# A change to a kernel

A Trainium2 kernel in Tile for eight cores. Each change is traced through the code before it is run; then its result is given, and at the end why.

## The inputs

From the reference program:

~~~python
D_MODEL = 1024
BATCH = 1
SEQ = 512
DEPTH = 2
GRID_W = 64
CTX_LEN = 256
Q_BLOCK = 128
EPS = 1e-6
ROPE_THETA = 10000.0
DA_HEADS = 4
DA_QK_DIM = 64
DA_V_DIM = 2 * DA_QK_DIM
DA_WIDTH = DA_HEADS * DA_V_DIM
GQ_HEADS = 8
GQ_KV_HEADS = 2
GQ_GROUP = GQ_HEADS // GQ_KV_HEADS
GQ_DIM = 128
GQ_WIDTH = GQ_HEADS * GQ_DIM
HY_WIDTH = 512
HY_ORDER = 2
HY_SHORT = 3
HY_EMB = 33
HY_BANDS = (HY_EMB - 1) // 2
HY_FFN = 64
HY_TARGET = 1e-2
HY_FAST_PCT = 0.3
HY_SLOW_PCT = 1.5
HY_MAX_DECAY = math.log(HY_TARGET) / HY_FAST_PCT
HY_MIN_DECAY = math.log(HY_TARGET) / HY_SLOW_PCT
HY_U = (HY_ORDER + 1) * HY_WIDTH
D_MIX = DA_WIDTH + GQ_WIDTH + HY_WIDTH
COL_SIZES = (DA_HEADS * 2 * DA_QK_DIM, DA_HEADS * 2 * DA_QK_DIM, DA_WIDTH, DA_WIDTH,
             GQ_WIDTH, GQ_KV_HEADS * GQ_DIM, GQ_KV_HEADS * GQ_DIM, GQ_WIDTH,
             HY_U, HY_WIDTH)
D_IN = sum(COL_SIZES)
kernel_name = 'hymba_style_diffattn_gqa_hyena_dit'
~~~

## The kernel

This version passes the check below. Parts that the changes do not touch are left out, as marked.

~~~python
import math
import numpy as np
import concourse.bass as bass
import concourse.tile as tile
from concourse import mybir
dt = mybir.dt
F32, BF, F16, F32R = dt.float32, dt.bfloat16, dt.float16, dt.float32r
AF = mybir.ActivationFunctionType
ALU = mybir.AluOpType
AX = mybir.AxisListType
PSUM = bass.MemoryType.PSUM
EPS = 1e-6
HYS = 64.0
GROUPS = [list(range(8))]
LX, LC = 512, 256
def input_shard_spec():
    c8 = ("core_a", "core_b", "hbm")
    return {
        "ada_w": (None, None, c8),
        "ada_b": (None, c8),
        "gq_out_g": (None, c8),
        "hy_bias": (None, c8),
        "hy_out_g": (None, c8),
    }
def _rope_tables(L, head_dim):
    rows = L // 64
    row = np.repeat(np.arange(rows), 64).astype(np.float32)
    col = np.tile(np.arange(64), rows).astype(np.float32)
    ad = head_dim // 2
    inv = (np.float32(10000.0) ** (-np.arange(0, ad, 2, dtype=np.float32) / np.float32(ad))).astype(np.float32)
    ar = row[:, None] * inv[None]
    ac = col[:, None] * inv[None]
    cos = np.concatenate([np.cos(ar), np.cos(ar), np.cos(ac), np.cos(ac)], 1)
    sin = np.concatenate([np.sin(ar), np.sin(ar), np.sin(ac), np.sin(ac)], 1)
    return cos.T.astype(np.float32), sin.T.astype(np.float32)
def _rot(head_dim):
    R = np.zeros((128, 128), np.float32)
    h = head_dim // 4
    for base in range(0, 128, 2 * h):
        for i in range(h):
            R[base + i + h, base + i] = -1.0
            R[base + i, base + i + h] = 1.0
    return R
# ... lines 44 to 54 stand in the diff
    f = np.linspace(1e-4, 15, 16, dtype=np.float32)[None]
    a = (f * w).astype(np.float32)
    return np.concatenate([t, np.cos(a), -np.sin(a)], -1).astype(np.float32).T
def _decay(L):
    t = np.linspace(0.0, 1.0, L, dtype=np.float32)[:, None]
    lo = math.log(1e-2) / 1.5
    hi = math.log(1e-2) / 0.3
    d = np.linspace(lo, hi, 512, dtype=np.float32)
    return np.exp(-t * np.abs(d)[None]).astype(np.float32)
def kernel(tc, ins, outs):
    nc = tc.nc
    V, S, T, G = nc.vector, nc.scalar, nc.tensor, nc.gpsimd
    out = outs[0]
    pid = nc.partition_id()
    half = pid % 2
    head = pid // 2
    grp = pid // 4
    def f32(ap):
        return ap.bitcast(F32)
# ... lines 74 to 81 stand in the diff
    d_cst = nc.inline_tensor(np.ascontiguousarray(cst), name="k_cst")
    d_id16 = nc.inline_tensor(ident.astype(np.float16), name="k_id16")
    d_idb = nc.inline_tensor(ident.astype(ml_dtypes.bfloat16), name="k_idb")
    d_rg = nc.inline_tensor(np.ascontiguousarray(np.stack([cosg, sing], 1)), name="k_rg")
# ... lines 86 to 92 stand in the diff
    with ExitStack() as es:
        P1 = es.enter_context(tc.tile_pool(name="one", bufs=1))
        P2 = es.enter_context(tc.tile_pool(name="two", bufs=2))
        P4 = es.enter_context(tc.tile_pool(name="four", bufs=4))
        PM = es.enter_context(tc.tile_pool(name="pm", bufs=4, space=PSUM))
        PS = es.enter_context(tc.tile_pool(name="ps2", bufs=2, space=PSUM))
        def mm(shape=(128, 512), d=F32, name="mm"):
            return PM.tile(list(shape), d, tag="mm", name=name)
        def s2(shape=(128, 1024), d=F32, name="s2"):
            return PS.tile(list(shape), d, tag="s2", name=name)
        stgs, R = [], {}
        def staging(name, items):
            n = 0
            for nm, cnt in items:
                R[nm] = (len(stgs), n)
                n += cnt
# ... lines 109 to 118 stand in the diff
            eng.dma_start(out=stgs[g][0][r:r + n, c0:c1], in_=src)
        def col(name, i=0, n=1, p=slice(0, 128)):
            g, r = R[name]
            return stgs[g][2][p, r + i:r + i + n]
        idb = P1.tile([128, 128], BF, name="idb")
        ld(nc.sync, "c", 8, ins["c"][:, :].rearrange("o (k p) -> (o k) p", p=128))
        ld(nc.scalar, "cc", 8, ins["c_ctx"][:].rearrange("(k p) -> k p", p=128))
        ld(nc.scalar, "ada_b", 6, ins["ada_b"][:, :].rearrange("l (j p) -> (l j) p", p=128))
        nc.sync.dma_start(out=idb[:], in_=d_idb[:, :])
        ld(nc.scalar, "norm_g", 16, ins["norm_g"][:, :].rearrange("l (j p) -> (l j) p", p=128))
        xin = [P1.tile([128, 2, 1024], BF, tag=t, name="xin_" + t) for t in ("hck", "PtG", "rd")]
        adw = [P1.tile([128, 8, 384], BF, tag="hxk", name="adw0")]
        nc.sync.dma_start(out=adw[0][:], in_=ins["ada_w"][0].rearrange("(k p) c -> p k c", p=128))
        nc.sync.dma_start(out=xin[0][:], in_=ins["ctx"][0].rearrange("(t p) c -> p t c", p=128))
        for i in range(2):
            nc.sync.dma_start(out=xin[1 + i][:], in_=ins["x"][0, 256 * i:256 * i + 256, :].rearrange("(t p) c -> p t c", p=128))
        cst_t = P1.tile([128, 384], F32R, name="cst")
        nc.scalar.dma_start(out=f32(cst_t[:]), in_=d_cst[:, :])
        identr, rotg, rotd = (cst_t[:, 128 * i:128 * i + 128] for i in range(3))
# ... lines 138 to 144 stand in the diff
        ld(nc.gpsimd, "sub_g", 2, ins["da_subln_g"][:, :])
        ld(nc.gpsimd, "final_g", 8, ins["final_g"][:].rearrange("(j p) -> j p", p=128))
        sw_ = ins["hy_short_w"][:, :, :].rearrange("l j c -> (l j) c")
        sb_ = ins["hy_short_b"][:, :]
        ld(nc.gpsimd, "wA", 6, sw_[:, bass.ds(pid * 64 + 512, 64)], 0, 64)
        ld(nc.gpsimd, "wA", 6, sw_[:, bass.ds(pid * 64, 64)], 64, 128)
        ld(nc.gpsimd, "wB", 6, sw_[:, bass.ds(pid * 64 + 1024, 64)], 0, 64)
        ld(nc.gpsimd, "bA", 2, sb_[:, bass.ds(pid * 64 + 512, 64)], 0, 64)
        ld(nc.gpsimd, "bA", 2, sb_[:, bass.ds(pid * 64, 64)], 64, 128)
        ld(nc.gpsimd, "bB", 2, sb_[:, bass.ds(pid * 64 + 1024, 64)], 0, 64)
        ld(nc.gpsimd, "ho_g", 2, ins["hy_out_g"][:, :], 64, 128)
        def const(name, val, d):
            t = P1.tile([128, 128], d, name=name)
            V.memset(f32(t[:]) if d == F32R else t[:], val)
            return t
# ... lines 160 to 167 stand in the diff
        def load_win(l, names):
            w = ins["w_in"][l].rearrange("(k p) c -> p k c", p=128)
            offs = {"kg": [grp * 128 + 3072], "qg": [pid * 128 + 2048], "gg": [pid * 128 + 3584],
                    "ka": [head * 128 + 512], "qa": [head * 128], "ga": [head * 128 + 1536],
                    "v": [grp * 128 + 3328, head * 128 + 1024],
                    "hA": [pid * 64 + 5120, pid * 64 + 4608], "hB": [pid * 64 + 5632, pid * 64 + 6144]}
            for nm in names:
                n = 256 if nm == "v" else 128
                pool = P2 if nm in ("kg", "ka", "v") else P1
                t = pool.tile([128, 8, n], BF, tag="w_" + nm, name=f"w_{nm}{l}")
                W[nm, l] = t
                o = offs[nm]
                step = n // len(o)
                for i, off in enumerate(o):
                    dsy(out=t[:, :, step * i:step * i + step], in_=w[:, :, bass.ds(off, step)])
        def load_wout(l):
            w = ins["w_out"][l]
            a = P1.tile([128, 8, 1024], BF, tag="wo_a", name=f"wo_a{l}")
            b = P1.tile([128, 8, 1024], BF, tag="wo_b", name=f"wo_b{l}")
            W["wo", l] = (b, a)
# ... lines 188 to 230 stand in the diff
            T.transpose(pt[:, 0:n], t[:, :], idb[0:n, 0:n])
            c = P1.tile([128, n], F32, name=f"cols{i}")
            V.tensor_copy(out=c[:], in_=pt[:, 0:n])
            stgs[i][2] = c
        to_cols(0)
        NLE = "natural_log_exp_and_others"
        S.preload_act_table_set(NLE)
        sth = P1.tile([128, 16], F32, name="sth")
        V.tensor_scalar(out=sth[:], in0=col("c", 0, 16), scalar1=-80.0, scalar2=None, op0=ALU.max)
        S.activation(sth[:], sth[:], AF.Exp, scale=-1.0)
        V.tensor_scalar(out=sth[:], in0=sth[:], scalar1=1.0, scalar2=None, op0=ALU.add)
        V.reciprocal(sth[:], sth[:])
        sil = P1.tile([128, 16], F32, name="sil")
        V.tensor_tensor(out=sil[:], in0=sth[:], in1=col("c", 0, 16), op=ALU.mult)
        silb = P1.tile([128, 2, 16], F16, name="silb")
        V.tensor_copy(out=silb[:, 0], in_=sil[:])
# ... lines 247 to 271 stand in the diff
        for g, tiles in ((0, [(0, 0), (0, 1)]), (1, [(1, 0), (1, 1), (2, 0), (2, 1)])):
# ... lines 273 to 285 stand in the diff
        for k in range(8):
            px = mm((128, 256), F32, "pxc")
            for t in range(2):
                T.matmul(px[:, 128 * t:128 * t + 128], lhsT=xn[0][:, t, 128 * k:128 * k + 128], rhs=identr, start=True, stop=True)
            if k % 2:
                V.tensor_scalar(out=hck[:, k], in0=px[:], scalar1=A1[:, k, 1:2], scalar2=SH[:, k, 1:2], op0=ALU.mult, op1=ALU.add)
            else:
                S.activation(hck[:, k], px[:], AF.Identity, scale=A1[:, k, 1:2], bias=SH[:, k, 1:2])
        for k in range(8):
            px = mm((128, 512), F32, "pxx")
            for t in range(4):
                T.matmul(px[:, 128 * t:128 * t + 128], lhsT=xn[1][:, t, 128 * k:128 * k + 128], rhs=identr, start=True, stop=True)
            if k % 2:
# ... lines 299 to 304 stand in the diff
        hg = P1.tile([128, 6], F32, name="hg")
        V.tensor_scalar(out=hg[:, 0:2], in0=col("go_g", 0, 2), scalar1=0.5, scalar2=None, op0=ALU.mult)
        for l in range(2):
            li = 0.8 - 0.6 * math.exp(-0.3 * l)
# ... lines 309 to 344 stand in the diff
            f, nat = (HCM if ctx else HXM)[l]
            w = 16 if ctx else 32
            def get(k):
                a = f(k)
                return a[:, :, bass.ds(half * w, w)] if qhalf else a
            return get
        def proj(w, get, n):
            p = mm((128, 512), F32, "pj")
            for k in range(8):
                T.matmul(p[:, 0:n], lhsT=w[:, k, :], rhs=get(k), start=(k == 0), stop=(k == 7))
            return p
        def gate_of(p, n, tag, pr=slice(0, 128)):
            th = P1.tile([128, 512], F32, tag="th", name="th")
            EPL["th"] = S.activation(th[pr, 0:n], p[pr, 0:n], AF.Tanh, scale=0.5)
            g = P1.tile([128, n], F16, tag=f"{tag}{n}", name=tag)
            V.scalar_tensor_tensor(out=g[pr], in0=th[pr, 0:n], scalar=1.0, in1=p[pr, 0:n], op0=ALU.add, op1=ALU.mult)
            return g, th
        def short_conv(l, p, nm, np_, n, ctx):
            wn, bn = ("wA", "bA") if nm == "hA" else ("wB", "bB")
            pr = slice(0, np_)
            taps = [col(wn, 3 * l + j, 1, pr) for j in range(3)]
            d = P1.tile([np_, n], F32, tag=f"c{nm}{n}", name=f"c{nm}")
            S.activation(d[:], p[pr, 0:n], AF.Identity, bias=col(bn, l, 1, pr), scale=taps[1])
            V.scalar_tensor_tensor(out=d[:, 1:n], in0=p[pr, 0:n - 1], scalar=taps[0], in1=d[:, 1:n], op0=ALU.mult, op1=ALU.add)
            V.scalar_tensor_tensor(out=d[:, 0:n - 1], in0=p[pr, 1:n], scalar=taps[2], in1=d[:, 0:n - 1], op0=ALU.mult, op1=ALU.add)
            return d
        def gates(l, ctx):
            n = LC if ctx else LX
            full, hq = mv(l, ctx), mv(l, ctx, True)
            p = proj(W["gg", l], full, n)
            gG, _ = gate_of(p, n, "gG")
            p = proj(W["ga", l], hq, n // 2)
            gA, _ = gate_of(p, n // 2, "gA")
            p = proj(W["hB", l], full, n)
            gH, th = gate_of(p, n, "gH", slice(64, 128))
            cB = short_conv(l, p, "hB", 64, n, ctx)
            p = proj(W["hA", l], full, n)
            cA = short_conv(l, p, "hA", 128, n, ctx)
            ut = P1.tile([64, n], F16, tag=f"ut{n}", name="ut")
            V.tensor_tensor(out=ut[:], in0=cA[0:64, :], in1=cB[:], op=ALU.mult)
            ST[l, ctx] = dict(gG=gG, gA=gA, gH=gH, cA=cA, ut=ut, n=n)
            return th
# ... lines 387 to 395 stand in the diff
            t = P1.tile([128, 512], F32, tag="lnt", name="lnt")
            n = int(np.prod(dst.shape[1:]))
            S.activation(t[:, 0:n], src, AF.Ln, bias=e[:, i:i + 1], scale=scale)
            S.activation(dst, t[:, 0:n], AF.Exp, scale=-0.5)
        def rope_to(qn, n, rot, cos, sin, dsts):
            pr_ = mm((128, 512), F32, "pr")
            T.matmul(pr_[:, 0:n], lhsT=rot, rhs=qn[:, 0:n], start=True, stop=True)
            t1 = P1.tile([128, 512], F32, tag="t1", name="t1")
            t2 = P1.tile([128, 512], F32, tag="t2", name="t2")
            sh = (lambda a: a) if len(cos.shape) == 2 else (lambda a: a.rearrange("p (r j) -> p r j", r=8))
            V.tensor_tensor(out=sh(t1[:, 0:n]), in0=sh(f32(qn[:, 0:n])), in1=cos, op=ALU.mult)
            V.tensor_tensor(out=sh(t2[:, 0:n]), in0=sh(pr_[:, 0:n]), in1=sin, op=ALU.mult)
            for d, sl in dsts:
                V.tensor_tensor(out=d, in0=t1[sl, 0:n], in1=t2[sl, 0:n], op=ALU.add)
        KV = {}
        def alloc_kv(l):
            KV[l] = (P2.tile([128, 768], F32R, tag="kgT", name=f"kgT{l}"),
                     P2.tile([128, 768], F32R, tag="kaT", name=f"kaT{l}"),
                     P2.tile([128, 6, 256], F16, tag="vsb", name=f"vsb{l}"))
        def keys(l, ctx):
            n = LC if ctx else LX
            b = 512 if ctx else 0
            kgT, kaT, vsb = KV[l]
# ... lines 419 to 425 left out
            rs = P1.tile([128, 512], F32, tag="rsk", name="rsk")
# ... lines 427 to 471 left out
        def queries_a(l, ctx):
            n = (LC if ctx else LX) // 2
            p = proj(W["qa", l], mv(l, ctx, True), n)
            if ctx:
                S.mul(q0[0:64, 256:384], p[0:64, 0:n], 0.125)
                S.mul(q1[64:128, 256:384], p[64:128, 0:n], 0.125)
            else:
                qn = P2.tile([128, 512], F32R, tag="qn", name="qna")
                S.mul(qn[:, 0:n], p[:, 0:n], 0.125)
                c, s = (rd[:, i].rearrange("p (r f) -> p r f", r=8)[:, :, bass.ds(half * 32, 32)] for i in range(2))
                rope_to(qn, n, rotd, c, s, [(q0[0:64, 0:256], slice(0, 64)), (q1[64:128, 0:256], slice(64, 128))])
        neglam = []
        def lambdas():
            lp = P1.tile([128, 2, 2, 64], F32, tag="th", name="lp")
            lv = lamb[:, :, :].rearrange("p (l i t) c -> p l i t c", l=2, i=2)
# ... lines 487 to 492 left out
            S.activation(le[:], ls[:], AF.Exp, bias=z[:])
            for l in range(2):
                li = 0.8 - 0.6 * math.exp(-0.3 * l)
                t = P1.tile([128, 1], F32, name=f"nlam{l}")
                V.tensor_tensor(out=t[:], in0=le[:, 2 * l + 1:2 * l + 2], in1=le[:, 2 * l:2 * l + 1], op=ALU.subtract)
                V.tensor_scalar(out=t[:], in0=t[:], scalar1=-li, scalar2=None, op0=ALU.add)
                neglam.append(t)
        HF = {}
# ... lines 501 to 518 stand in the diff
            pn = mm((128, 64), F32, "pn")
            for st in range(nt):
# ... lines 521 to 551 stand in the diff
        def exchange(recv, send):
            with tc.collective(replica_groups=GROUPS, shared_outs=[recv], sems=1) as cc:
                inc = cc.remote_dma_broadcast_einops(recv, send, remote_sem=cc.sems[0], rearrange="R p S f -> S p R f")
                cc.wait_inc(cc.sems[0], inc, acquire=[recv])
        def slabs(ctx):
            if ctx:
                s = P1.tile([128, 8, 144], F16, tag="snd_g", name="snd_c")
                r = P1.tile([128, 8, 144], F16, tag="rcv_g", name="rcv_c")
                return [(t[:, :, 0:64], t[:, :, 64:80], t[:, :, 80:144]) for t in (s, r)], (s, r)
            o = []
            for t in ("snd", "rcv"):
                o.append((P1.tile([128, 8, 128], F16, tag=t + "_h", name=t + "_h")[:], P1.tile([128, 8, 32], F16, tag=t + "_a", name=t + "_a")[:],
                          P1.tile([128, 8, 128], F16, tag=t + "_g", name=t + "_g")[:]))
# ... lines 565 to 567 left out
        def hyena(l, ctx, snd):
# ... lines 569 to 572 left out
            D = dc if ctx else dx
            H = HF[l, ctx]
# ... lines 575 to 577 left out
            us = P1.tile([128, 4, 64], F16, tag="us", name="us")
# ... lines 579 to 585 left out
            t1, t2 = tt[:, 0], tt[:, 1]
# ... lines 587 to 595 left out
            zh = P1.tile([128, 512], F32, tag="zh", name="zh")
# ... lines 597 to 635 left out
        def gq_attn(l, ctx, snd):
            st_ = ST[l, ctx]
            n, qT, sc = st_["n"], st_["qT"], st_["sclq"]
            kgT, _, vsb = KV[l]
# ... lines 640 to 656 left out
        def da_attn(l, ctx, snd):
            st_ = ST[l, ctx]
            n = st_["n"] // 2
            _, kaT, vsb = KV[l]
# ... lines 661 to 663 left out
            Pt = P1.tile([128, 6, 256], F16, tag="PtD", name="PtD")
            for t in range(n // 128):
                sl = slice(b0 + 128 * t, b0 + 128 * t + 128)
                Pa, ma = softmax_rows(q0[:, sl], kaT, c0, c1, None, "a")
                Pb, mb = softmax_rows(q1[:, sl], kaT, c0, c1, None, "b")
                V.tensor_tensor(out=mb[:, 1:2], in0=mb[:, 3:4], in1=neglam[l][:], op=ALU.mult)
                V.tensor_scalar(out=Pa[:, 0:nk], in0=Pa[:, 0:nk], scalar1=ma[:, 3:4], scalar2=None, op0=ALU.mult)
                V.scalar_tensor_tensor(out=Pa[:, 0:nk], in0=Pb[:, 0:nk], scalar=mb[:, 1:2], in1=Pa[:, 0:nk], op0=ALU.mult, op1=ALU.add)
                to_keys(Pa, Pt, t, nk)
            nj = nk // 128
            O = mm((128, 512), F32, "Oa")
            for j in range(nj):
                T.matmul(O[:, 0:n], lhsT=vsb[:, c0 // 128 + j, 128:256], rhs=Pt[:, j, 0:n], start=(j == 0), stop=(j == nj - 1))
            sq = P2.tile([128, 512], F32R, tag="sqk", name="sqd")
            S.activation(sq[:, 0:n], O[:, 0:n], AF.Square)
            pm_ = mm((128, 512), F32, "pmd")
# ... lines 680 to 686 stand in the diff
            pm_ = mm((128, 96), F32, "pst")
            for r in range(8):
                T.matmul(pm_[:, 0:w], lhsT=s1024[:], rhs=rcv[:, r, w:2 * w].bitcast(BF), start=(r == 0), stop=(r == 7))
            rs = P1.tile([128, 64], F32, tag="rst" + nm, name="rst")
            rsq(rs[:, 0:w], pm_[:, 0:w], i, scale)
            return rs
        def out_ha(l, ctx, rh, ra):
# ... lines 694 to 696 left out
            rs = rms_scale(rh, w, 2, "h", 2.0)
            mh = P1.tile([128, 4, 64], F16, tag="mh", name="mh")
            rv = rh.rearrange("p (i t) f -> p i t f", t=2)
            for t in range(2):
                pr = slice(64 * t, 64 * t + 64)
                V.tensor_tensor(out=mh[pr, :, 0:w], in0=rv[pr, :, t, 0:w], in1=rs[pr, 0:w].unsqueeze(1).to_broadcast([64, 4, w]), op=ALU.mult)
            py = mm((128, 8, w), F32, "pyr")
            for j in range(8):
                for i in range(4):
                    T.matmul(py[:, j], lhsT=b[:, 4 + i, 128 * j:128 * j + 128], rhs=mh[:, i, 0:w], start=(i == 0), stop=False)
                for h in range(4):
                    T.matmul(py[:, j], lhsT=b[:, h, 128 * j:128 * j + 128], rhs=ra[:, 2 * h:2 * h + 2, :], start=False, stop=(h == 3))
            t = P1.tile([128, 8, 64], F32, tag="yg", name="yg")
# ... lines 710 to 712 left out
        def out_g(l, ctx, rg_):
# ... lines 714 to 716 left out
            rs = rms_scale(rg_, w, 0, "g")
            gs = P1.tile([128, 8, 64], F32, tag="hxt", name="gs")
            V.tensor_tensor(out=gs[:, :, 0:w], in0=rs[:, 0:w].unsqueeze(1).to_broadcast([128, 8, w]),
                            in1=adall[l][2][:, :, int(ctx):int(ctx) + 1].to_broadcast([128, 8, w]), op=ALU.mult)
            t = P1.tile([128, 8, 64], F32, tag="yg", name="yg2")
# ... lines 722 to 729 left out
        def norm_own(ctx):
            w = 32 if ctx else 64
            xs = xT[:, :, 64:96] if ctx else xT[:, :, 0:64]
            sq = P1.tile([128, 8, 64], F32R, tag="zh", name="sqx")
# ... lines 734 to 739 left out
            rs = P1.tile([128, 64], F32, tag="rsx", name="rsx")
            rsq(rs[:, 0:w], pm_[:, 0:w])
            return xs, rs[:, 0:w].unsqueeze(1).to_broadcast([128, 8, w]), w
        def next_h(ctx):
            A1, SH, _ = adall[1]
            i = int(ctx)
            xs, rb, w = norm_own(ctx)
            t = P1.tile([128, 8, 64], F32, tag="hxt", name="hxt")
            V.tensor_tensor(out=t[:, :, 0:w], in0=xs, in1=A1[:, :, i:i + 1].to_broadcast([128, 8, w]), op=ALU.mult)
            V.tensor_tensor(out=t[:, :, 0:w], in0=t[:, :, 0:w], in1=rb, op=ALU.mult)
            hl = P1.tile([128, 8, w], F16, tag=f"hl{i}", name=f"hl{i}")
            V.tensor_tensor(out=hl[:], in0=t[:, :, 0:w], in1=SH[:, :, i:i + 1].to_broadcast([128, 8, w]), op=ALU.add)
            h = P1.tile([128, 8, 8, w], F16, tag="hc" if ctx else "wo_a", name=f"hall{i}")
            with tc.collective(replica_groups=GROUPS, shared_outs=[h[:]], sems=1) as cc:
                inc = cc.remote_dma_broadcast_einops(h[:].rearrange("p r k f -> p r (k f)"), hl[:].rearrange("p k f -> p (k f)"), remote_sem=cc.sems[0], repeat="R p f -> S p R f")
                cc.wait_inc(cc.sems[0], inc, acquire=[h[:]])
            nat = P1.tile([128, 8, 8 * w], F16, tag="hck" if ctx else "hxk", name=f"hnat{i}")
            for kk in range(2):
                V.tensor_copy(out=nat[:, 4 * kk:4 * kk + 4, :].rearrange("p k (r f) -> p k r f", r=8), in_=h[:].rearrange("p r k f -> p k r f")[:, 4 * kk:4 * kk + 4])
            (HCM if ctx else HXM)[1] = (lambda k: h[:, :, k, :], nat)
        xT = P1.tile([128, 8, 96], F32, name="xT")
        for kk in range(2):
            px = mm((128, 4, 96), BF, "px")
# ... lines 763 to 769 stand in the diff
        alloc_kv(0)
        keys(0, True)
        queries_g(0, True)
        queries_a(0, True)
        lambdas()
        make_filter(0, True)
        (sc, rc), (sct, rct) = slabs(True)
        gq_attn(0, True, sc[2])
# ... lines 778 to 788 stand in the diff
        da_attn(0, False, sx[1])
        exchange(rx[1], sx[1])
        out_ha(0, True, rc[0], rc[1])
        out_g(0, True, rc[2])
        next_h(True)
        load_win(1, ("kg", "ka", "v"))
        gq_attn(0, False, sx[2])
# ... lines 796 to 802 stand in the diff
        keys(1, True)
        th = gates(1, False)
        phase(1, th)
        keys(1, False)
        queries_g(1, False)
        queries_a(1, False)
        load_wout(1)
# ... lines 810 to 818 left out
        xs, rb, w = norm_own(False)
        t = P1.tile([128, 8, 64], F32, tag="hxt", name="xft")
        V.tensor_tensor(out=t[:], in0=xs, in1=col("final_g", 0, 8).unsqueeze(2).to_broadcast([128, 8, 64]), op=ALU.mult)
        ob = P1.tile([128, 8, 64], BF, tag="hl0", name="ob")
        V.tensor_tensor(out=ob[:], in0=t[:], in1=rb, op=ALU.mult)
        pf = mm((64, 8, 128), BF, "pf")
        for k in range(8):
            T.transpose(pf[:, k, :], ob[:, k, :], idb[:, :])
        orow = P1.tile([64, 1024], BF, tag="yg", name="orow")
        V.tensor_copy(out=orow[:], in_=pf[:].rearrange("p k c -> p (k c)"))
        ev = P1.tile([64, 8, 1024], BF, tag="wo_b", name="ev")
        with tc.collective(replica_groups=GROUPS, shared_outs=[ev[:]], sems=1) as cc:
            inc = cc.remote_dma_broadcast_einops(ev[:], orow[:], remote_sem=cc.sems[0], repeat="R p f -> S p R f")
            cc.wait_inc(cc.sems[0], inc, acquire=[ev[:]])
        nc.sync.dma_start(out=out[0].rearrange("(r p) c -> p r c", p=64), in_=ev[:])
~~~

## The check

Each version is built for the chip and then run in the instruction-level simulator with its race detector on. The run must end, and the outputs must be finite and agree with the reference within bounds. A version can fail by a data race, a semaphore race, a deadlock, NaN or inf, wrong values, a read of memory that it has not written, or a refusal by the build. The simulator fills memory that was never written with NaN and refuses most reads of bytes that still belong to an earlier tile. Tile gives a tile its slot at its first write; tiles of one tag take their slots in the order in which the code first writes them, while other ready work may be reordered; a deadlock over slots is found when the kernel is built.

## Change 1, to the kernel above

~~~diff
--- before.py
+++ after.py
@@ -44,11 +44,12 @@
 def _dft(L):
     k = np.arange(L, dtype=np.float64)
     s = np.arange(L, dtype=np.float64)
-    ang = np.pi * np.mod((2 * s[:, None] + 1) * (2 * k[None] + 1), 8 * L) / (4 * L)
-    th = np.pi * (2 * k + 1) / (2 * L)
-    cw = np.cos(th / 2).reshape(L // 128, 128).T
-    sw = np.sin(th / 2).reshape(L // 128, 128).T
-    return np.cos(ang).astype(np.float16), np.sin(ang).astype(np.float16), cw.astype(np.float32), sw.astype(np.float32)
+    odd = 2 * k[None] + 1
+    ang = np.pi * np.mod((2 * s[:, None] + 1) * odd, 8 * L) / (4 * L)
+    an0 = np.pi * np.mod(s[:, None] * odd, 4 * L) / (2 * L)
+    def tab(f, a):
+        return f(a).astype(np.float16).reshape(L // 128, 128, L).transpose(1, 0, 2).reshape(128, -1)
+    return np.cos(ang).astype(np.float16), np.sin(ang).astype(np.float16), np.concatenate([tab(np.cos, an0), tab(np.sin, an0)], 1)
 def _zfeat(L):
     t = np.linspace(0.0, 1.0, L, dtype=np.float32)[:, None]
     w = (2.0 * math.pi * np.arange(L, dtype=np.float32)[:, None] / L).astype(np.float32)
@@ -74,8 +75,8 @@
     cosg, sing = _rope_tables(LX, 128)
     cosd1, sind1 = _rope_tables(LX, 64)
     cosd, sind = np.concatenate([cosd1, cosd1], 0), np.concatenate([sind1, sind1], 0)
-    C2x, S2x, cwx, swx = _dft(512)
-    C2c, S2c, cwc, swc = _dft(256)
+    C2x, S2x, Fx = _dft(512)
+    C2c, S2c, Fc = _dft(256)
     import ml_dtypes
     ident = np.eye(128, dtype=np.float32)
     cst = np.concatenate([ident, _rot(128), _rot(64)], 1)
@@ -86,7 +87,7 @@
     d_rd = nc.inline_tensor(np.ascontiguousarray(np.stack([cosd, sind], 1)), name="k_rd")
     d_dx = nc.inline_tensor(np.ascontiguousarray(np.stack([C2x, S2x], 0)), name="k_dx")
     d_dc = nc.inline_tensor(np.ascontiguousarray(np.stack([C2c, S2c], 0)), name="k_dc")
-    d_tw = nc.inline_tensor(np.ascontiguousarray(np.concatenate([cwx, swx, cwc, swc], 1)), name="k_tw")
+    d_f = nc.inline_tensor(np.ascontiguousarray(np.concatenate([Fx, Fc], 1)), name="k_f")
     d_z = nc.inline_tensor(np.ascontiguousarray(np.concatenate([_zfeat(512), _zfeat(256)], 1)), name="k_z")
     d_dec = nc.inline_tensor(np.ascontiguousarray(np.concatenate([_decay(512), _decay(256)], 0)), name="k_dec")
     from contextlib import ExitStack
@@ -109,10 +110,10 @@
             t = P1.tile([n, 128], BF, name=name)
             stgs.append([t, n, None])
             return t
-        stA = staging("stgA", (("c", 8), ("cc", 8), ("ada_b", 6), ("norm_g", 16)))
+        stA = staging("stgA", (("c", 8), ("cc", 8), ("ada_b", 6), ("norm_g", 16),
+                               ("b1", 1), ("b2", 1), ("b3", 1), ("fr", 1)))
         stB = staging("stgB", (("final_g", 8), ("q_g", 2), ("k_g", 2), ("go_g", 2), ("sub_g", 2),
-                               ("wA", 6), ("bA", 2), ("wB", 6), ("bB", 2), ("ho_g", 2),
-                               ("b1", 1), ("b2", 1), ("b3", 1), ("fr", 1)))
+                               ("wA", 6), ("bA", 2), ("wB", 6), ("bB", 2), ("ho_g", 2)))
         V.memset(stB[:], 0.0)
         def ld(eng, name, n, src, c0=0, c1=128):
             g, r = R[name]
@@ -138,7 +139,7 @@
         id16 = P1.tile([128, 128], F16, name="id16")
         nc.scalar.dma_start(out=id16[:], in_=d_id16[:, :])
         for nm, key in (("b1", "hy_b1"), ("b2", "hy_b2"), ("b3", "hy_b3"), ("fr", "hy_freq")):
-            ld(nc.gpsimd, nm, 1, ins[key][:, :].rearrange("(o l) i -> o (l i)", o=1))
+            ld(nc.scalar, nm, 1, ins[key][:, :].rearrange("(o l) i -> o (l i)", o=1))
         ld(nc.gpsimd, "q_g", 2, ins["gq_q_g"][:, :])
         ld(nc.gpsimd, "k_g", 2, ins["gq_k_g"][:, :])
         ld(nc.gpsimd, "go_g", 2, ins["gq_out_g"][:, :])
@@ -160,8 +161,8 @@
         o128 = const("o128", 1.0 / 128, F32R)
         o1024 = const("o1024", 1.0 / 1024, F32R)
         s1024 = const("s1024", 1.0 / 1024, BF)
-        eps3 = P1.tile([128, 3], F32, name="eps3")
-        for i, e in enumerate((EPS, EPS * 128, EPS / (HYS * HYS))):
+        eps3 = P1.tile([128, 5], F32, name="eps3")
+        for i, e in enumerate((EPS, EPS * 128, EPS / (HYS * HYS), EPS * LX * LX, EPS * LC * LC)):
             V.memset(eps3[:, i:i + 1], e)
         W = {}
         dsy = nc.sync.dma_start
@@ -188,43 +189,15 @@
             dsy(out=b[:, 0:4], in_=w[0:512, :].rearrange("(k p) c -> p k c", p=128))
             dsy(out=b[:, 4:8], in_=w[1536:2048, :].rearrange("(k p) c -> p k c", p=128))
             dsy(out=a[:], in_=w[512:1536, :].rearrange("(k p) c -> p k c", p=128))
-        adw.append([P1.tile([128, 8, 128], BF, tag=t, name="adw1" + t) for t in ("snd_h", "rcv_h", "snd_g")])
-        for j in range(3):
-            dsy(out=adw[1][j][:], in_=ins["ada_w"][1, :, 128 * j:128 * j + 128].rearrange("(k p) c -> p k c", p=128))
-        load_win(0, ("gg", "ga", "hB", "hA"))
-        zt = P2.tile([33, 768], F32, tag="vsb", name="zt")
-        dsy(out=zt[:], in_=d_z[:, :])
+        zt = P1.tile([33, 96], F32, name="zt")
+        dsy(out=zt[:, 0:64], in_=d_z[:, bass.ds(pid * 64, 64)])
+        dsy(out=zt[:, 64:96], in_=d_z[:, bass.ds(pid * 32 + 512, 32)])
         w1b = P1.tile([33, 2, 64], BF, name="w1b")
         dsy(out=w1b[:], in_=ins["hy_w1"][:, :, :].rearrange("l i j -> i l j"))
         w2b = P1.tile([128, 64], BF, name="w2b")
         dsy(out=w2b[:], in_=ins["hy_w2"][:, :, :].rearrange("l i j -> (l i) j"))
         w3b = P1.tile([128, 64], BF, name="w3b")
         dsy(out=w3b[:], in_=ins["hy_w3"][:, :, :].rearrange("l i j -> (l i) j"))
-        w4b = P1.tile([128, 2, 64], BF, name="w4b")
-        dsy(out=w4b[:], in_=ins["hy_w4"][:, :, :].rearrange("l i (d c) -> (l i) d c", d=2)[:, :, bass.ds(pid * 64, 64)])
-        dec = P1.tile([128, 6, 64], F32, name="dec")
-        dsy(out=dec[:], in_=d_dec[:, :].rearrange("(s p) c -> p s c", p=128)[:, :, bass.ds(pid * 64, 64)])
-        tw = P1.tile([128, 12], F32, name="tw")
-        dsy(out=tw[:], in_=d_tw[:, :])
-        skb = P1.tile([128, 2, 64], BF, name="skb")
-        dsy(out=skb[:], in_=ins["hy_bias"][:, :].rearrange("(o l) c -> o l c", o=1).to_broadcast([128, 2, 64]))
-        lamb = P1.tile([128, 8, 64], BF, tag="hl0", name="lamb")
-        dsy(out=lamb[:], in_=ins["da_lambda"][:, :, :].rearrange("(o l) i c -> o (l i) c", o=1).to_broadcast([128, 8, 64]))
-        load_win(0, ("kg", "qg"))
-        dx = P1.tile([128, 2, 4, 512], F16, name="dx")
-        for i in range(2):
-            dsy(out=dx[:, i], in_=d_dx[i].rearrange("(s p) f -> p s f", p=128))
-        dc = P1.tile([128, 2, 2, 256], F16, name="dc")
-        for i in range(2):
-            dsy(out=dc[:, i], in_=d_dc[i].rearrange("(s p) f -> p s f", p=128))
-        rg = P1.tile([128, 2, 512], F32, name="rg")
-        dsy(out=rg[:], in_=d_rg[:, :, :])
-        load_win(0, ("ka", "v", "qa"))
-        rd = P1.tile([128, 2, 512], F32, name="rd")
-        dsy(out=rd[:], in_=d_rd[:, :, :])
-        xr = P1.tile([96, 1024], BF, tag="hxt", name="xr")
-        dsy(out=xr[0:64, :], in_=ins["x"][0, bass.ds(pid * 64, 64), :])
-        dsy(out=xr[64:96, :], in_=ins["ctx"][0, bass.ds(pid * 32, 32), :])
         def to_cols(i):
             t, n, _ = stgs[i]
             pt = mm((128, 128), BF, "pt")
@@ -247,25 +220,59 @@
         V.tensor_tensor(out=silb[:, 1], in0=sil[:], in1=silb[:, 0], op=ALU.subtract)
         silv = silb[:, :, :].rearrange("p h (c k) -> p k h c", c=2)
         adall = {}
-        def ada(l):
+        def ada(l, pay=None):
             ap_ = mm((128, 3, 4), F32, "ap_")
             for j in range(3):
                 for k in range(8):
                     T.matmul(ap_[:, j, :].rearrange("p (h c) -> p h c", h=2), lhsT=adw[0][:, k, 128 * j:128 * j + 128] if l == 0 else adw[1][j][:, k], rhs=silv[:, k], start=(k == 0), stop=(k == 7))
             a1 = P1.tile([128, 3, 4], F32, name=f"a1_{l}")
             V.tensor_copy(out=a1[:], in_=ap_[:])
-            mine = P1.tile([128, 3, 2], F32, name=f"adm{l}")
-            V.tensor_tensor(out=mine[:], in0=a1[:, :, 0:2], in1=a1[:, :, 2:4], op=ALU.add)
-            V.scalar_tensor_tensor(out=mine[:], in0=mine[:], scalar=1.0, in1=col("ada_b", 3 * l, 3).unsqueeze(2).to_broadcast([128, 3, 2]), op0=ALU.mult, op1=ALU.add)
-            every = P1.tile([128, 8, 6], F32, name=f"ade{l}")
+            F = 6 if pay is None else 54
+            if pay is None:
+                pay = P1.tile([128, 6], F32, name=f"adm{l}")
+            mine = pay[:, 0:6].rearrange("p (j c) -> p j c", c=2)
+            V.tensor_tensor(out=mine, in0=a1[:, :, 0:2], in1=a1[:, :, 2:4], op=ALU.add)
+            V.scalar_tensor_tensor(out=mine, in0=mine, scalar=1.0, in1=col("ada_b", 3 * l, 3).unsqueeze(2).to_broadcast([128, 3, 2]), op0=ALU.mult, op1=ALU.add)
+            if l == 0:
+                adw.append([P1.tile([128, 8, 128], BF, tag=t, name="adw1" + t) for t in ("snd_h", "rcv_h", "snd_g")])
+                V.tensor_copy(out=adw[1][0][:, 0, 0:6], in_=pay[:, 0:6])
+            every = P1.tile([128, 8, F], F32, tag="yg" if l else "ade0", name=f"ade{l}")
             with tc.collective(replica_groups=GROUPS, shared_outs=[every[:]], sems=1) as cc:
-                inc = cc.remote_dma_broadcast_einops(every[:], mine[:].rearrange("p j c -> p (j c)"), remote_sem=cc.sems[0], repeat="R p f -> S p R f")
+                inc = cc.remote_dma_broadcast_einops(every[:], pay[:], remote_sem=cc.sems[0], repeat="R p f -> S p R f")
                 cc.wait_inc(cc.sems[0], inc, acquire=[every[:]])
-            av = every[:, :, :].rearrange("p r (j c) -> p (r j) c", c=2)
+            av = P1.tile([128, 24, 2], F32, name=f"av{l}")
+            V.tensor_copy(out=av[:].rearrange("p (r j) c -> p r (j c)", r=8), in_=every[:, :, 0:6])
             n1 = P1.tile([128, 8, 2], F32, name=f"n1_{l}")
             V.scalar_tensor_tensor(out=n1[:], in0=av[:, 8:16, :], scalar=1.0, in1=col("norm_g", 8 * l, 8).unsqueeze(2).to_broadcast([128, 8, 2]), op0=ALU.add, op1=ALU.mult)
             adall[l] = (n1, av[:, 0:8], av[:, 16:24])
+            return every
         ada(0)
+        for j in range(3):
+            dsy(out=adw[1][j][:], in_=ins["ada_w"][1, :, 128 * j:128 * j + 128].rearrange("(k p) c -> p k c", p=128))
+        load_win(0, ("gg", "ga", "hB", "hA"))
+        w4b = P1.tile([128, 2, 64], BF, name="w4b")
+        dsy(out=w4b[:], in_=ins["hy_w4"][:, :, :].rearrange("l i (d c) -> (l i) d c", d=2)[:, :, bass.ds(pid * 64, 64)])
+        dec = P1.tile([128, 6, 64], F32, name="dec")
+        dsy(out=dec[:], in_=d_dec[:, :].rearrange("(s p) c -> p s c", p=128)[:, :, bass.ds(pid * 64, 64)])
+        skb = P1.tile([128, 2, 64], BF, name="skb")
+        dsy(out=skb[:], in_=ins["hy_bias"][:, :].rearrange("(o l) c -> o l c", o=1).to_broadcast([128, 2, 64]))
+        lamb = P1.tile([128, 8, 64], BF, tag="hl0", name="lamb")
+        dsy(out=lamb[:], in_=ins["da_lambda"][:, :, :].rearrange("(o l) i c -> o (l i) c", o=1).to_broadcast([128, 8, 64]))
+        load_win(0, ("kg", "qg"))
+        dx = P1.tile([128, 2, 4, 512], F16, name="dx")
+        for i in range(2):
+            dsy(out=dx[:, i], in_=d_dx[i].rearrange("(s p) f -> p s f", p=128))
+        dc = P1.tile([128, 2, 2, 256], F16, name="dc")
+        for i in range(2):
+            dsy(out=dc[:, i], in_=d_dc[i].rearrange("(s p) f -> p s f", p=128))
+        rg = P1.tile([128, 2, 512], F32, name="rg")
+        dsy(out=rg[:], in_=d_rg[:, :, :])
+        load_win(0, ("ka", "v", "qa"))
+        rd = P1.tile([128, 2, 512], F32, name="rd")
+        dsy(out=rd[:], in_=d_rd[:, :, :])
+        xr = P1.tile([96, 1024], BF, tag="hxt", name="xr")
+        dsy(out=xr[0:64, :], in_=ins["x"][0, bass.ds(pid * 64, 64), :])
+        dsy(out=xr[64:96, :], in_=ins["ctx"][0, bass.ds(pid * 32, 32), :])
         hxk = P1.tile([128, 8, 512], F16, tag="hxk", name="hxk0")
         hck = P1.tile([128, 8, 256], F16, tag="hck", name="hck0")
         xn = {0: P1.tile([128, 2, 1024], F32R, tag="wo_b", name="xnc"), 1: P1.tile([128, 4, 1024], F32R, tag="wo_a", name="xnx")}
@@ -273,13 +280,19 @@
             nt = len(tiles)
             ss = P1.tile([128, nt], F32, name=f"ss{g}")
             for i, (a, b) in enumerate(tiles):
-                jk = P1.tile([128, 1024], BF, tag="rsk", name="junk")
-                S.activation(jk[:], xin[a][:, b], AF.Square, accum_out=ss[:, i:i + 1])
+                jk = P1.tile([128, 1024], BF, tag="rsk" if i % 2 else "th", name="junk")
+                if g and i % 2:
+                    V.scalar_tensor_tensor(out=jk[:], in0=xin[a][:, b], scalar=1.0, in1=xin[a][:, b], op0=ALU.mult, op1=ALU.mult, accum_out=ss[:, i:i + 1])
+                else:
+                    S.activation(jk[:], xin[a][:, b], AF.Square, accum_out=ss[:, i:i + 1])
             rs = P1.tile([128, nt], F32, name=f"rs0_{g}")
             S.activation(ss[:], ss[:], AF.Ln, scale=1.0 / 1024, bias=eps3[:, 0:1])
             last_exp = S.activation(rs[:], ss[:], AF.Exp, scale=-0.5)
             for i, (a, b) in enumerate(tiles):
-                V.tensor_scalar(out=xn[g][:, i], in0=xin[a][:, b], scalar1=rs[:, i:i + 1], scalar2=None, op0=ALU.mult)
+                if g and i == 3:
+                    S.activation(xn[g][:, i], xin[a][:, b], AF.Identity, scale=rs[:, i:i + 1])
+                else:
+                    V.tensor_scalar(out=xn[g][:, i], in0=xin[a][:, b], scalar1=rs[:, i:i + 1], scalar2=None, op0=ALU.mult)
         with tc.issue_after(last_exp.ins):
             S.preload_act_table_set("silu_and_others")
         A1, SH, _ = adall[0]
@@ -299,6 +312,8 @@
                 V.tensor_scalar(out=hxk[:, k], in0=px[:], scalar1=A1[:, k, 0:1], scalar2=SH[:, k, 0:1], op0=ALU.mult, op1=ALU.add)
             else:
                 S.activation(hxk[:, k], px[:], AF.Identity, scale=A1[:, k, 0:1], bias=SH[:, k, 0:1])
+        ftab = P1.tile([128, 5120], F16, tag="wo_a", name="ftab")
+        dsy(out=ftab[:], in_=d_f[:, :])
         HXM = {0: (lambda k: hxk[:, k, :].rearrange("p (r f) -> p r f", r=8), hxk)}
         HCM = {0: (lambda k: hck[:, k, :].rearrange("p (r f) -> p r f", r=8), hck)}
         to_cols(1)
@@ -309,36 +324,36 @@
             V.tensor_scalar(out=hg[:, 2 + l:3 + l], in0=col("sub_g", l), scalar1=0.5 * (1.0 - li), scalar2=None, op0=ALU.mult)
         V.tensor_scalar(out=hg[:, 4:6], in0=col("ho_g", 0, 2), scalar1=0.5, scalar2=None, op0=ALU.mult)
         w1f = P1.tile([33, 128], F32, tag="mh", name="w1f")
-        G.tensor_copy(out=w1f[:], in_=w1b[:].rearrange("p l j -> p (l j)"))
+        V.tensor_copy(out=w1f[:], in_=w1b[:].rearrange("p l j -> p (l j)"))
         wbd = []
         for i, wb in enumerate((w2b, w3b)):
             t = P1.tile([128, 128], F32, tag=("snd_a", "rcv_a")[i], name=f"wbd{i}")
             G.memset(t[:], 0.0)
             for l in range(2):
-                G.tensor_copy(out=t[64 * l:64 * l + 64, 64 * l:64 * l + 64], in_=wb[64 * l:64 * l + 64, :])
+                V.tensor_copy(out=t[64 * l:64 * l + 64, 64 * l:64 * l + 64], in_=wb[64 * l:64 * l + 64, :])
             wbd.append(t)
         MAGIC = 1.5 * 2.0 ** 23
-        h3 = P1.tile([128, 768], F16, name="h3")
+        pay = P1.tile([128, 54], F32, name="pay")
         hin = None
         for i in range(3):
-            a = P2.tile([128, 768], F32, tag="kgT", name="mlp_a")
-            kk = P2.tile([128, 768], F32, tag="kgT", name="mlp_k")
-            for b, e in ((0, 512), (512, 768)):
-                p = mm((128, 512), F32, "pmlp")
-                if i == 0:
-                    T.matmul(p[:, 0:e - b], lhsT=w1f[:], rhs=zt[:, b:e], start=True, stop=True)
-                else:
-                    T.matmul(p[:, 0:e - b], lhsT=wbd[i - 1][:], rhs=hin[:, b:e], start=True, stop=True)
-                V.tensor_scalar(out=a[:, b:e], in0=p[:, 0:e - b], scalar1=col(f"b{i + 1}"), scalar2=col("fr"), op0=ALU.add, op1=ALU.mult)
+            a = P1.tile([128, 96], F32, tag="mlpa", name=f"mlp_a{i}")
+            kk = P1.tile([128, 96], F32, tag="mlpk", name=f"mlp_k{i}")
+            p = mm((128, 96), F32, "pmlp")
+            T.matmul(p[:], lhsT=(w1f if i == 0 else wbd[i - 1])[:], rhs=(zt if i == 0 else hin)[:], start=True, stop=True)
+            V.tensor_scalar(out=a[:], in0=p[:], scalar1=col(f"b{i + 1}"), scalar2=col("fr"), op0=ALU.add, op1=ALU.mult)
             V.tensor_scalar(out=kk[:], in0=a[:], scalar1=1.0 / (2 * math.pi), scalar2=MAGIC, op0=ALU.mult, op1=ALU.add)
             V.tensor_scalar(out=kk[:], in0=kk[:], scalar1=MAGIC, scalar2=-2 * math.pi, op0=ALU.subtract, op1=ALU.mult)
             V.tensor_tensor(out=a[:], in0=a[:], in1=kk[:], op=ALU.add)
             V.tensor_scalar(out=a[:], in0=a[:], scalar1=3.1415925, scalar2=-3.1415925, op0=ALU.min, op1=ALU.max)
             if i < 2:
-                hin = P2.tile([128, 768], F32, tag="kaT", name="mlp_h")
+                hin = P1.tile([128, 96], F32, tag="mlph", name=f"mlp_h{i}")
                 S.activation(hin[:], a[:], AF.Sin)
             else:
-                S.activation(h3[:], a[:], AF.Sin)
+                S.activation(pay[:, 6:54].bitcast(F16), a[:], AF.Sin)
+        evp = ada(1, pay)
+        h3 = P1.tile([128, 768], F16, name="h3")
+        for b, e, o in ((0, 64, 0), (64, 96, 512)):
+            V.tensor_copy(out=h3[:, o:o + 8 * (e - b)].rearrange("p (r f) -> p r f", r=8), in_=evp[:, :, 6:54].bitcast(F16)[:, :, b:e])
         EPL = {}
         ST = {}
         def mv(l, ctx, qhalf=False):
@@ -387,9 +402,9 @@
         def phase(l, th):
             with tc.issue_after(EPL["th"].ins):
                 S.preload_act_table_set(NLE)
-            e = P1.tile([128, 3], F32, name=f"epl{l}")
-            V.scalar_tensor_tensor(out=e[64:128], in0=th[64:128, 0:3], scalar=0.0, in1=eps3[64:128], op0=ALU.mult, op1=ALU.add)
-            V.scalar_tensor_tensor(out=e[0:64], in0=th[64:128, 0:3], scalar=0.0, in1=eps3[0:64], op0=ALU.mult, op1=ALU.add)
+            e = P1.tile([128, 5], F32, name=f"epl{l}")
+            V.scalar_tensor_tensor(out=e[64:128], in0=th[64:128, 0:5], scalar=0.0, in1=eps3[64:128], op0=ALU.mult, op1=ALU.add)
+            V.scalar_tensor_tensor(out=e[0:64], in0=th[64:128, 0:5], scalar=0.0, in1=eps3[0:64], op0=ALU.mult, op1=ALU.add)
             EPL["e"] = e
         def rsq(dst, src, i=0, scale=1.0):
             e = EPL["e"]
@@ -501,18 +516,16 @@
         def make_filter(l, ctx):
             nt = 2 if ctx else 4
             p0 = 512 if ctx else 0
-            D = dc if ctx else dx
-            two = 8 if ctx else 0
-            cw = tw[:, two:two + nt].unsqueeze(2).to_broadcast([128, nt, 64])
-            sw = tw[:, two + nt:two + 2 * nt].unsqueeze(2).to_broadcast([128, nt, 64])
+            L = 128 * nt
+            o = 4096 if ctx else 0
+            F = ftab[:, o:o + 2 * nt * L].rearrange("p (i s f) -> p i s f", i=2, s=nt)
             ph = mm((128, nt, 2, 64), F32, "ph")
             for st in range(nt):
                 T.matmul(ph[:, st], lhsT=h3[64 * l:64 * l + 64, p0 + 128 * st:p0 + 128 * st + 128], rhs=w4b[64 * l:64 * l + 64], start=True, stop=True)
             hf = P1.tile([128, 4, 2, 64], F32, tag="t1", name="hf")
             hf = hf[:, 0:nt]
             so = 4 if ctx else 0
-            for dd in range(2):
-                V.tensor_tensor(out=hf[:, :, dd], in0=ph[:, :, dd], in1=dec[:, so:so + nt], op=ALU.mult)
+            V.tensor_tensor(out=hf, in0=ph[:], in1=dec[:, so:so + nt].unsqueeze(2).to_broadcast([128, nt, 2, 64]), op=ALU.mult)
             V.memset(hf[0:1, 0, 1, :], 0.0)
             sq = P2.tile([128, 4, 2, 64], F32R, tag="sqk", name="hfsq")
             S.activation(sq[:, 0:nt], hf, AF.Square)
@@ -521,31 +534,19 @@
                 for dd in range(2):
                     T.matmul(pn[:], lhsT=o1024[:], rhs=sq[:, st, dd], start=(st == 0 and dd == 0), stop=(st == nt - 1 and dd == 1))
             rq = P1.tile([128, 64], F32, tag="hfrs", name="hfrs")
-            rsq(rq[:], pn[:], 0, 1024.0)
-            ad = P1.tile([128, 4, 2, 64], F16, tag="us", name="hfad")
-            G.tensor_tensor(out=ad[:, 0:nt, 0], in0=hf[:, :, 0], in1=hf[:, :, 1], op=ALU.add)
-            G.tensor_tensor(out=ad[:, 0:nt, 1], in0=hf[:, :, 0], in1=hf[:, :, 1], op=ALU.subtract)
-            ps = []
+            rsq(rq[:], pn[:], 4 if ctx else 3, 1024.0 * L * L)
+            V.tensor_tensor(out=hf, in0=hf, in1=rq[:].unsqueeze(1).unsqueeze(1).to_broadcast([128, nt, 2, 64]), op=ALU.mult)
+            ad = P1.tile([128, 2, 4, 64], F16, tag="us", name="hfad")
+            V.tensor_tensor(out=ad[:, 0, 0:nt], in0=hf[:, :, 0], in1=hf[:, :, 1], op=ALU.add)
+            V.tensor_tensor(out=ad[:, 1, 0:nt], in0=hf[:, :, 0], in1=hf[:, :, 1], op=ALU.subtract)
+            H = P1.tile([128, 2, nt, 64], F32, tag=f"H{l}{int(ctx)}", name=f"H{l}{int(ctx)}")
+            p = mm((128, 2, nt, 64), F32, "pH")
             for i in range(2):
-                p = mm((128, nt, 2, 64), F32, "pH")
                 for ft in range(nt):
                     for st in range(nt):
-                        T.matmul(p[:, ft], lhsT=D[:, i, st, 128 * ft:128 * ft + 128], rhs=ad[:, st], start=(st == 0), stop=(st == nt - 1))
-                ps.append(p)
-            pc, pss = ps
-            H = P1.tile([128, 2, nt, 64], F32, tag=f"H{l}{int(ctx)}", name=f"H{l}{int(ctx)}")
-            t = P1.tile([128, 2, 4, 64], F32, tag="t2", name="hft")
-            V.tensor_tensor(out=H[:, 0], in0=pc[:, :, 0], in1=cw, op=ALU.mult)
-            V.tensor_tensor(out=t[:, 0, 0:nt], in0=pss[:, :, 0], in1=sw, op=ALU.mult)
-            V.tensor_tensor(out=H[:, 1], in0=pss[:, :, 1], in1=cw, op=ALU.mult)
-            V.tensor_tensor(out=t[:, 1, 0:nt], in0=pc[:, :, 1], in1=sw, op=ALU.mult)
-            G.tensor_tensor(out=H[:, 0], in0=H[:, 0], in1=t[:, 0, 0:nt], op=ALU.add)
-            G.tensor_tensor(out=H[:, 1], in0=H[:, 1], in1=t[:, 1, 0:nt], op=ALU.subtract)
-            rb = rq[:].unsqueeze(1).to_broadcast([128, nt, 64])
-            G.tensor_tensor(out=H[:, 0], in0=H[:, 0], in1=rb, op=ALU.mult)
-            G.tensor_tensor(out=H[:, 1], in0=H[:, 1], in1=rb, op=ALU.mult)
-            G.tensor_tensor(out=H[:, 0], in0=H[:, 0], in1=skb[:, l].unsqueeze(1).to_broadcast([128, nt, 64]), op=ALU.add)
-            V.tensor_scalar(out=H[:], in0=H[:], scalar1=1.0 / (128 * nt), scalar2=None, op0=ALU.mult)
+                        T.matmul(p[:, i, ft], lhsT=F[:, i, st, 128 * ft:128 * ft + 128], rhs=ad[:, i, st], start=(st == 0), stop=(st == nt - 1))
+            V.scalar_tensor_tensor(out=H[:, 0], in0=skb[:, l].unsqueeze(1).to_broadcast([128, nt, 64]), scalar=1.0 / L, in1=p[:, 0], op0=ALU.mult, op1=ALU.add)
+            S.copy(H[:, 1], p[:, 1])
             HF[l, ctx] = H
         Y = P1.tile([128, 2, 4, 128], F16, name="Y")
         G.memset(Y[:], 0.0)
@@ -680,7 +681,7 @@
             T.matmul(pm_[:, 0:n], lhsT=o128[:], rhs=sq[:, 0:n], start=True, stop=True)
             rs = P1.tile([128, 512], F32, tag="rsk", name="rsd")
             rsq(rs[:, 0:n], pm_[:, 0:n])
-            oa = P1.tile([128, 256], F32, tag="oa", name="oa")
+            oa = P1.tile([128, 256], F32, tag="zh", name="oa")
             V.tensor_tensor(out=oa[:, 0:n], in0=O[:, 0:n], in1=rs[:, 0:n], op=ALU.mult)
             V.scalar_tensor_tensor(out=snd, in0=dv(oa[:, 0:n]), scalar=hg[:, 2 + l:3 + l], in1=dv(st_["gA"][:]), op0=ALU.mult, op1=ALU.mult)
         def rms_scale(rcv, w, i, nm, scale=1.0):
@@ -763,7 +764,6 @@
             for k in range(4):
                 T.transpose(px[:, k, :], xr[:, 128 * (4 * kk + k):128 * (4 * kk + k) + 128], idb[0:96, 0:96])
             V.tensor_copy(out=xT[:, 4 * kk:4 * kk + 4, :], in_=px[:])
-        ada(1)
         th = gates(0, True)
         th = gates(0, False)
         phase(0, th)
@@ -778,11 +778,12 @@
         da_attn(0, True, sc[1])
         hyena(0, True, sc[0])
         exchange(rct[:], sct[:])
+        make_filter(0, False)
+        make_filter(1, False)
+        load_wout(0)
         keys(0, False)
         queries_g(0, False)
         queries_a(0, False)
-        load_wout(0)
-        make_filter(0, False)
         (sx, rx), _ = slabs(False)
         hyena(0, False, sx[0])
         exchange(rx[0], sx[0])
@@ -796,7 +797,6 @@
         exchange(rx[2], sx[2])
         load_win(1, ("gg", "ga", "hB", "hA", "qg", "qa"))
         out_ha(0, False, rx[0], rx[1])
-        make_filter(1, False)
         out_g(0, False, rx[2])
         next_h(False)
         alloc_kv(1)
~~~

### Trace

1. Hunks in order.
   - `_dft` returns one F16 table instead of `cw, sw`; `d_f` replaces `d_tw`.
   - `b1,b2,b3,fr` move from stgB to stgA, and their loads move to `nc.scalar`.
   - `eps3` grows to 5 columns.
   - `zt` becomes [33,96] per core. The large loads move behind `ada(0)`.
   - `ada` takes `pay`; `every` is [128,8,F], with tag `yg` for l=1. A copy into `adw[1][0]` precedes its DMA.
   - The sum of squares is shared between S and V; `junk` alternates `th`/`rsk`.
   - `ftab` takes tag `wo_a`.
   - The MLP runs on 96 columns and is gathered by `ada(1, pay)`.
   - `phase` uses 5 columns. `make_filter` is rewritten. `oa` moves to tag `zh`.
   - Both remaining filters move ahead of `load_wout(0)`.

2. Does the table equal the old twiddle? The old H[0] is Σad0·(cos A·cos(th/2)+sin A·sin(th/2)) with A = π(2s+1)(2k+1)/4L and th/2 = π(2k+1)/4L, which is cos(A−th/2) = cos(πs(2k+1)/2L). `an0` is π·mod(s·odd,4L)/2L, and 4L·π/2L = 2π, so the modulus is a whole period. H[1] was sin A·cos − cos A·sin, which is sin of the same angle on ad1. These match.

3. Layout. `tab` puts s=128·st+p at partition p, block st, then frequency. Width for L=512 is 2·4·512=4096 and for 256 is 2·2·256=1024, in total 5120, as `ftab` has. ctx uses `o = 4096`, and the slice 4096:5120 rearranges to (2,2,256). For i=1, st=3, ft=3 on x, the columns are 2048+1536+384 = 3968 to 4096, inside.

4. Is b1 written under stgA before `to_cols(0)`? The `ld(nc.scalar, nm, 1, ...)` lines precede it. Rows are 8+8+6+16+4 = 42, and b1 to fr take rows 38 to 41. stgA is not memset, so every row must be full: the rearranged [2,64] source fills columns 0:128. The transpose has n=42 and stgB has 34; both are even, so the pairing of 2-byte transpose outputs stays in place. Does the move to an HWDGE queue need a cast? The Trainium skill page on DMA lets only SWDGE cast. `hy_w1`, `hy_bias` and `norm_g` already go into BF tiles from sync or scalar; the dtypes of these four inputs are not printed. Nothing printed makes them differ.

5. Normalisation. Old: (Σ+EPS)^-½, later divided by L. New: `rsq(rq[:], pn[:], 4 if ctx else 3, 1024.0 * L * L)` gives (L²Σ+EPS·L²)^-½, which is 1/L times the old one. Index 3 is LX, index 4 is LC, so the choice is right. `phase` fills `e[0:64]` and `e[64:128]` over all 5 columns, and `th` has 512. The skip is `skb/L + p`, as before.

6. Does F16 `ad` lose too much at 1/512? Unit-norm taps over 1024 entries are about 0.03, so about 6e-5 after scaling, at the edge of F16 normals. With subnormal spacing 6e-8, the rounding is at most 3e-8 per tap, about 5e-7 summed at random over 512 to 1024 taps, against H near 2e-3. That is a few 1e-4 relative, tolerable. If a PE flushed subnormals the loss would be larger; the Trainium skill does not say.

7. PSUM in `make_filter`. `p` is 2·4·64·4 = 2048 B, one bank. Each group p[:, i, ft] runs st=0..nt−1 and ends before the next `start`. The Trainium skill page on PSUM says that first_mm clears bits across the bank, not data, so finished groups keep their sums. V reads p[:,0] and S reads p[:,1] in one bank, a collision if simultaneous; Tile serialises two engines on one bank within a tensor. Each V instruction has one PSUM operand. Live mm tiles are ph, pn, p: three of four.

8. Shapes there: `dec[:, so:so+nt].unsqueeze(2)` gives [128,nt,1,64] broadcast to [128,nt,2,64], equal to `ph`. `rq` broadcasts over two unit dims. `ad` is [128,2,4,64] and only 0:nt is written and read. The Square reads `hf` before the in-place multiply, and tile tracking keeps that order.

9. The MLP and gather. zt columns 0:64 are pid·64 onward, and 64:96 are 512+pid·32 onward. Core 7 reads 448:512 and 736:768, inside 768. `pay[:, 6:54].bitcast(F16)` is 96 halves, the activation's count. In h3, r=7 lands at 448:512 and at 512+224 = 736:768. Pay columns 0:6 come from `mine` and 6:54 from Sin before the send, so all 54 are written. `mlph` has one buffer: the i=1 write depends on the matmul that read the i=0 tile, so no cycle.

10. Is `every` freed too soon? adall now holds `av`, copied out, and h3 copies the rest, so `yg` can go to `out_ha`. Its 1728 B fit in 2048. `wait_inc` with acquire orders the readers after the arrivals. Every core reaches the collectives in the same order.

11. `adw[1][0]`: V writes [:,0,0:6] first, then the DMA writes the whole tile; the overlap orders the two. `adw[1][1]` and `[2]` are written by their DMAs before `ada(1)` reads them. All three are read before `slabs` reuses the tags.

12. Slot `wo_a`: xn[1], ftab, wo_a0, hall, wo_a1. Is ftab read after wo_a0's first write? The filters called in the printed lines are (0,True), (0,False), (1,False), and all precede `load_wout(0)`, which closes it. ftab's DMA waits for xn[1]'s matmuls; they need `ada(0)` and earlier loads, nothing queued behind ftab on sync. `rd` waits for xin[2]'s readers, which need nothing behind it either.

13. Tag `zh`: `oa` is 1 KiB in a 2 KiB slot, written and read inside `da_attn`. No zh tile from `hyena` or `norm_own` shows a use across that call, although parts of `hyena` are left out. `junk` in `th` and `rsk` is 2048 B, the size of both slots.

14. V's square sum: two BF SBUF inputs at partition 0, F32 `accum_out` into `ss[:, i:i+1]`, the other columns by S; Ln reads afterwards. That it sums rather than applying another reduction is the builder's meaning of `accum_out`, not printed. The S Identity into `xn[1][:, 3]` takes a per-partition scale; Identity is filler in each table set.

15. `tw` is removed; its printed readers were only in `make_filter`. The left-out body of `hyena` takes `D` and `H`; whether it names `tw` is not shown. Space growth is under about 1 KiB, so it is skipped.

16. Weighing: no step leads to a failure on the printed lines. The riskiest new access is `ftab` in the slot of `load_wout(0)`, closed by `make_filter(1, False)` standing before it; next is the reduced F16 range of `ad`. The forecast is a pass.

Verdict before the run: it passes the check (chance of passing: 84 in 100).

### Result

The version passed the check.

## Why change 1 passed

A near version deadlocked:

~~~text
concourse.bass_interp.DeadlockException: Deadlock detected!
Tile wo_a0_999 (needed by I-1003, InstDMACopy from kernel.py::191) is waiting for a slot of tag 'wo_a' of pool 'one' (bufs=1); all of that tag's slots are held by ftab_389.
Tile wo_b1_2039 (needed by I-2040, InstDMACopy from kernel.py::189) is waiting for a slot of tag 'wo_b' of pool 'one' (bufs=1); all of that tag's slots are held by wo_b0_1000.
If the tiles on a line above must be live at the same time, raise bufs= for their tag or give some of them another tag.
Core 0, ins I-1321, InstMatmult from kernel.py::728 deadlocked waiting for instruction I-1003, InstDMACopy from kernel.py::191 to complete in instruction I-1321
[cut]
~~~

From that version to this one:

~~~diff
--- before.py
+++ after.py
@@ -779,9 +779,10 @@
         hyena(0, True, sc[0])
         exchange(rct[:], sct[:])
+        make_filter(0, False)
+        make_filter(1, False)
+        load_wout(0)
         keys(0, False)
         queries_g(0, False)
         queries_a(0, False)
-        load_wout(0)
-        make_filter(0, False)
         (sx, rx), _ = slabs(False)
         hyena(0, False, sx[0])
@@ -797,5 +798,4 @@
         load_win(1, ("gg", "ga", "hB", "hA", "qg", "qa"))
         out_ha(0, False, rx[0], rx[1])
-        make_filter(1, False)
         out_g(0, False, rx[2])
         next_h(False)
~~~

The place most likely to break is the single slot of tag `wo_a` in pool `one` (bufs=1). `ftab` holds it, and `load_wout(0)` must give it to `wo_a0`. Tile gives a slot at the first write, in code order per tag, and with bufs=1 only after every access to the earlier tile is done. The `ftab` readers are the `pH` matmuls of `make_filter`.

The near version called `load_wout(0)` before `make_filter(0, False)` and left `make_filter(1, False)` after `out_g(0, True, rc[2])`. Its message shows the DMA I-1003 waiting for `wo_a0` with "slots are held by ftab_389", and matmul I-1321 waiting for I-1003. By the line numbers, line 728 falls in the left-out body of `out_g`, whose first call is `out_g(0, True, rc[2])`. The layer-1 filter's matmuls write PSUM tiles of tag `mm` whose first writes come behind that matmul's tile, of the same tag, in code order; so they cannot run, and `ftab` is never released. `make_filter(0, False)` after the load would not by itself close this ring: it stands before both layer-0 calls of `out_g` (not run alone). The `wo_b1` line follows: `wo_b0` is held because one of its readers, `out_ha(0, False, rx[0], rx[1])`, stands behind the same matmul.

Here both filters stand before `load_wout(0)`, so every printed read of `ftab` precedes the first write of `wo_a0`. The slot rule comes from the settled Tile rule; the holder from the message.

The trace in hindsight. The forecast was right. Step 12 decided it: it listed the `wo_a` order as xn[1], ftab, wo_a0, hall, wo_a1 and closed on the filters preceding `load_wout(0)`; step 16 named that access as the riskiest. The pass settles, for the simulator, the doubts of step 4 (dtype of the moved bias loads), step 6 (F16 range of `ad`), step 13 (`zh` inside left-out `hyena`), step 14 (`accum_out` summing) and step 15 (whether `hyena` names `tw`). Steps 13 and 15 rested on left-out lines, step 14 on builder meaning. Subnormal handling on a chip stays not run.

To carry over. When a constant table is parked in a one-buffer tag that a later weight load reuses, list every call that reads the table and check that all of them precede the load; one reader held behind a matmul that needs the new tile, as by the first-write order of a tag that both write, makes a deadlock.
